# A change to a kernel

A Trainium2 kernel in Tile. Each change is traced through the code before it is run; then its result is given, and at the end why.

## The inputs

From the reference program:

~~~python
D_MODEL = 2048
BATCH = 1
SEQ = 256
DEPTH = 1
N_MIXERS = 3
D_FF = 4 * D_MODEL
D_PLE = 256
NORM_EPS = 1e-6
LN_EPS = 1e-5
NEG = -1e30
NSA_HEADS = 16
NSA_KV_HEADS = 4
NSA_HPG = NSA_HEADS // NSA_KV_HEADS
NSA_HEAD_DIM = D_MODEL // NSA_HEADS
NSA_CMP_LEN = 32
NSA_CMP_STRIDE = 16
NSA_CMP_HIDDEN = NSA_HEAD_DIM
NSA_SEL_LEN = 64
NSA_SEL_TOPK = 16
NSA_SEL_LOCAL = 2
NSA_WINDOW = 512
NSA_Q_BLOCK = 32
NSA_FORCE = 1e9
NSA_IN_WIDTH = NSA_HEADS * NSA_HEAD_DIM + 6 * NSA_KV_HEADS * NSA_HEAD_DIM + 3 * NSA_HEADS
CONV_WIDTH = 31
CONV_INNER = D_MODEL
GLA_HEADS = 4
GLA_DK = D_MODEL // 2 // GLA_HEADS
GLA_DV = D_MODEL // GLA_HEADS
GLA_GATE_RANK = 16
GLA_GATE_NORM = 16.0
GLA_CHUNK = 64
GLA_IN_WIDTH = 2 * GLA_HEADS * GLA_DK + 2 * GLA_HEADS * GLA_DV + GLA_GATE_RANK
N_MIXERS_2 = 4
HEAD_DIM = 64
N_HEADS = D_MODEL // HEAD_DIM
N_KV_HEADS = N_HEADS // 4
GQA_GROUP = N_HEADS // N_KV_HEADS
WINDOW = 128
Q_BLOCK = 128
DIFF_HEADS = D_MODEL // (2 * HEAD_DIM)
def setup_inputs(seed=0):
    out = dict(first_inputs(seed))
    for name, value in second_inputs(seed + 1).items():
        if name != "x":
            out[name + "_2"] = value
    return out
def setup_inputs(seed=0):
    import zlib
    import numpy as np
    out = dict(_drawn_inputs(seed))
    spreads = {}
    factors = {'norm_mix': 6.166,
     'norm_ffn': 9.225,
     'norm_ple': 200.0,
     'nsa_cmp_pos_k': 22.749,
     'nsa_cmp_pos_v': 35.265,
     'swa_sinks_2': 3.333,
     'p': 8.0,
     'ple_w_proj': 8.0,
     'ple_w_gate': 8.0}
    for name, (base, spread) in spreads.items():
        noise = np.random.default_rng([zlib.crc32(name.encode()), seed]).standard_normal(out[name].shape)
        drawn = base * np.exp(spread * noise) if base else spread * noise
        out[name] = __import__('jax').numpy.asarray(drawn.astype(out[name].dtype))
    for name, factor in factors.items():
        out[name] = (out[name] * factor).astype(out[name].dtype)
    return out
~~~

## The kernel

This version passes the check below. Parts that the changes do not touch are left out, as marked.

~~~python
import math
import numpy as np
import concourse.bass as bass
from concourse import mybir
F32 = mybir.dt.float32
F32R = mybir.dt.float32r
AF = mybir.ActivationFunctionType
ALU = mybir.AluOpType
P = 128
S = 256
D = 2048
KD = D // P
NEG = -1e30
EPS = 1e-6
G = 4
CMP_L = 32
CMP_STRIDE = 16
N_CMP = 15
NSA_SCALE = 128 ** -0.5
SWA_HEADS = 32
SWA_SCALE = 0.125
BUCKETS = 32
BAND = 383
BANDP = 384
# ... lines 25 to 30 stand in the diff
W_SPLIT = 4
V_MIX, V_FFN, V_PLE, V_FIN = 0, 16, 32, 48
V_G2 = 64
V_CONV = 128
V_POSK = V_CONV + 3 * 88
V_POSV = V_POSK + CMP_L
# ... lines 37 to 39 left out
NV = V_W2V + P
# ... lines 41 to 43 left out
C_CVALID = 544
NC_ = 576
# ... lines 46 to 54 stand in the diff
        j, i = divmod(t, 4)
        for h in (8 * j + i, 8 * j + 4 + i):
            cols.extend(range(64 * h, 64 * h + 64))
    return np.asarray(cols)
def _conv_tiles(q):
    return [(i, NFF2 + i) for i in range(q * QUART, (q + 1) * QUART)]
# ... lines 61 to 104 stand in the diff
    pad = -n % 16
    flat = np.concatenate(out + [np.zeros((pad, P, P), np.float32)])
    return np.ascontiguousarray(flat.reshape(-1, 16, P, P).transpose(0, 2, 1, 3)).reshape(-1, P, 16 * P)
def _cols(v):
    return v.reshape(-1, P).T
def _vectors(a):
    out = np.empty((P, NV), np.float32)
    for at, name in ((V_MIX, "norm_mix"), (V_FFN, "norm_ffn"), (V_PLE, "norm_ple")):
        out[:, at : at + 16] = _cols(a[name][0])
    out[:, V_FIN : V_FIN + 16] = _cols(a["norm_final"])
    out[:, V_G2 : V_G2 + 64] = _cols(a["norm_g_2"][0])
    out[:, V_CONV : V_CONV + 264] = _cols(a["ffn_conv_2"][0])
    out[:, V_POSK : V_POSK + CMP_L] = a["nsa_cmp_pos_k"][0].T
    out[:, V_POSV : V_POSV + CMP_L] = a["nsa_cmp_pos_v"][0].T
    heads = [h for t in range(16) for h in (8 * (t // 4) + t % 4,) * 2 + (8 * (t // 4) + 4 + t % 4,) * 2]
    out[:, V_SINK : V_SINK + 64] = a["swa_sinks_2"][0][heads][None, :]
# ... lines 121 to 126 stand in the diff
    c[:, C_ONE : C_ONE + P] = 1.0
    i = np.arange(P)
    c[:, C_MASK + P : C_MASK + 2 * P] = np.where(i[None, :] <= i[:, None], 0.0, NEG)
    end = np.arange(16) * CMP_STRIDE + CMP_L - 1
    for qb in range(2):
        ok = (end[None, :] <= (i + qb * P)[:, None]) & (np.arange(16) < N_CMP)[None, :]
# ... lines 133 to 141 left out
    band = np.zeros((BUCKETS, 2 * BANDP), np.float32)
    band[bucket, np.arange(BANDP)] = 1.0 / SWA_SCALE
    band[:, BANDP:] = np.where(seen, 0.0, NEG)[None, :]
    return c, band
class Weights:
    def __init__(self, nc, pool, src):
        self.nc, self.pool, self.src = nc, pool, src
        self.n = src.shape[0]
        self.at = self.n_dma = self.n_split = 0
        self.raw, self.hi, self.lo = {}, {}, {}
    def load(self, upto, engine=None):
        while self.n_dma < min(upto, self.n):
            c = self.n_dma
            t = self.pool.tile([P, 16 * P], F32, tag="w_raw", name=f"w_raw{c}", bufs=W_RAW)
            half = UNIT * P
# ... lines 157 to 163 left out
    def split(self, upto):
        nc = self.nc
        while self.n_split < min(upto, 2 * self.n):
            u = self.n_split
            self.load(u // 2 + 1)
# ... lines 169 to 176 stand in the diff
                self.raw.pop(u // 2)
                self.load(u // 2 + 1 + W_RAW)
    def take(self, n=1):
        u, o = divmod(self.at, UNIT)
        assert o + n <= UNIT
        if o == 0:
            self.split(u + 1 + LOOK)
            self.hi.pop(u - 1, None)
            self.lo.pop(u - 1, None)
        self.at += n
        s = slice(o * P, (o + n) * P)
        return self.hi[u][:, s], self.lo[u][:, s]
class Program:
    def __init__(self, tc, ins, out):
        self.tc, self.nc, self.ins, self.out = tc, tc.nc, ins, out
        self.uid = 0
    def tile(self, pool, shape, dtype, tag, bufs=1):
        self.uid += 1
        return pool.tile(shape, dtype, tag=tag, name=f"{tag}_{self.uid}", bufs=bufs)
    def tmp(self, tag, bufs=2, shape=(P, S), dtype=F32):
        return self.tile(self.base, list(shape), dtype, tag, bufs)
    def ps_mm(self):
        return self.tile(self.psum, [P, 512], F32, "mm", 2)
    def ps_att(self):
        return self.tile(self.psum, [P, 512], F32, "att", 6)
    def slot(self, i, dtype):
        pool = self.base if i < 16 else self.pool_y if i < 24 else self.pool_z
        return self.tile(pool, [P, 512], dtype, f"slot{i}")
    def vec(self, col):
        return self.vecs[:, col : col + 1]
    def mm(self, ps, xs):
        nc, n = self.nc, len(xs)
        for i, x in enumerate(xs):
# ... lines 210 to 224 stand in the diff
        nc.scalar.activation(t, ps[:, S : 2 * S], AF.Copy)
        z = self.tmp("z", 4) if out is None else out
        nc.vector.tensor_tensor(z, ps[:, :S], t, op=ALU.add)
        return z
    def split(self, hi, lo, src, gain=None):
        nc = self.nc
        if gain is None:
            nc.scalar.activation(hi, src, AF.Copy)
            nc.vector.tensor_tensor(lo, src, hi.bitcast(F32), op=ALU.subtract)
        else:
            nc.scalar.activation(hi, src, AF.Copy, scale=gain)
            nc.vector.scalar_tensor_tensor(lo, src, gain, hi.bitcast(F32), op0=ALU.mult, op1=ALU.subtract)
    def split512(self, dst, src, gain=None):
        self.split(dst[:, :S], dst[:, S : 2 * S], src, gain)
    def add_square(self, acc, src, first):
        nc = self.nc
        if first:
            nc.gpsimd.tensor_tensor(acc, src, src, op=ALU.mult)
        else:
# ... lines 244 to 262 stand in the diff
        nc.vector.reciprocal(r, y)
        a = self.tmp("rs_a", 2, (P, 2))
        nc.vector.tensor_tensor(a, r, r, op=ALU.mult)
        nc.vector.tensor_tensor(a, a, ve, op=ALU.mult)
        nc.vector.tensor_scalar(a, a, -0.5, 1.5, op0=ALU.mult, op1=ALU.add)
# ... lines 268 to 279 stand in the diff
        return out
    def build(self):
        tc, nc, ins = self.tc, self.nc, self.ins
        self.base = tc.alloc_tile_pool(name="base", bufs=1)
        self.psum = tc.alloc_tile_pool(name="psum", bufs=1, space=bass.MemoryType.PSUM)
        self.dram = tc.alloc_tile_pool(name="dram", bufs=1, space=bass.MemoryType.DRAM)
        self.w = Weights(nc, self.base, ins["w"])
        self.vecs = self.tile(self.base, [P, NV], F32, "vecs")
        cst = self.tile(self.base, [P, NC_], F32, "cst")
        self.ident = cst[:, C_ID : C_ID + P]
        self.ones = cst[:, C_ONE : C_ONE + P]
# ... lines 291 to 297 stand in the diff
        self.w.load(1)
        for i in range(1, 8):
            nc.sync.dma_start(x0[i], ins["x"][:, 2 * i : 2 * i + 2])
# ... lines 301 to 306 stand in the diff
        for k in range(KD):
            src = x0[k // 2][:, k % 2]
            if k % 4 == 0 and k < 12:
                self.w.split(k // 4 + 1)
            x = self.slot(k, F32R)
            self.split512(x, src, self.vec(V_MIX + k))
# ... lines 313 to 320 left out
        for pool in (self.pool_z, self.pool_y, self.dram, self.psum, self.base):
            pool.release()
# ... lines 323 to 348 stand in the diff
            vlo[name] = self.tile(pool, [P, 2, 512], F32R, f"vlo_{name}")
            ps_v[name] = [self.ps_att(), self.ps_att()]
            self.mm_rows(ps_v[name], xs)
# ... lines 352 to 358 stand in the diff
        ps = self.ps_att()
        hi, lo = self.w.take(8)
        hi, lo = (a[:, : 48 * KD].rearrange("p (k c) -> p k c", k=KD) for a in (hi, lo))
        for b in range(2):
            o_ps = ps[:, 48 * b : 48 * (b + 1)]
            for k in range(KD):
                xh, xl = xs[k][:, b * P : (b + 1) * P], xs[k][:, S + b * P : S + (b + 1) * P]
# ... lines 366 to 369 left out
        for b in range(2):
            nc.scalar.activation(gates[:, b].rearrange("p h c -> p (h c)"), ps[:, 48 * b : 48 * (b + 1)],
                                 AF.Sigmoid, scale=rc[:, b : b + 1])
        def project(out):
            ps = self.ps_mm()
            self.mm(ps, xs)
            z = self.total(ps)
            if out is None:
# ... lines 378 to 409 stand in the diff
            ps0, ps1 = self.ps_att(), [self.ps_att(), self.ps_att()]
            for h in range(2):
                q = qs[2 * i + h]
# ... lines 413 to 496 left out
        def values(i):
# ... lines 498 to 516 left out
            both = ps.rearrange("p (h t) -> p h t", h=2)
# ... lines 518 to 520 left out
        def after():
            nonlocal step
            for f, i in todo.pop(step, []):
                f(i)
# ... lines 525 to 595 stand in the diff
        nc.vector.tensor_tensor(z, ps[:, :60], t, op=ALU.add)
        h = self.tile(pool, [P, 60], F32, f"ch_{name}")
        nc.scalar.activation(h, z, AF.Silu)
        ps = self.ps_att()
        if name == "k":
            nc.tensor.matmul(ps[:, :60], lhsT=self.vecs[:, V_W2K : V_W2K + P], rhs=h, start=True, stop=True)
            src = ps[:, :60].rearrange("p (g n) -> p g n", g=G)
            self.split(kc[:, 0, :, :N_CMP], kc[:, 1, :, :N_CMP], src)
        else:
            for g in range(G):
                nc.tensor.matmul(ps[:N_CMP, g * P : (g + 1) * P], lhsT=h[:, g * N_CMP : (g + 1) * N_CMP],
# ... lines 607 to 646 stand in the diff
        self.pool_z = tc.alloc_tile_pool(name="slots_z", bufs=1)
# ... lines 648 to 687 stand in the diff
        rb = None
        for j in range(4):
# ... lines 690 to 704 stand in the diff
        vh = self.tile(pool, [P, 2, 4, 192], F32R, "vh")
        vl = self.tile(pool, [P, 2, 4, 192], F32R, "vl")
        for t in (vh, vl):
            nc.gpsimd.memset(t[:, :, :, 64:128].bitcast(F32), 0.0)
        ps_v = [self.ps_att(), self.ps_att()]
        self.mm_rows(ps_v, xs)
        for b in range(2):
            src = ps_v[b].rearrange("p (j a d) -> p j a d", j=4, a=2)
# ... lines 713 to 715 left out
        o, qs, sm, pt = {}, {}, {}, {}
# ... lines 717 to 768 left out
        def values(t):
# ... lines 770 to 772 left out
            first = True
            for b in range(2):
                for h in range(2):
                    dst = ps[:, b * P : S]
                    n = S - b * P
                    c = slice(h * n, (h + 1) * n)
                    ph, pl = (h0, l0) if b == 0 else (h1, l1)
                    v_h, v_l = (v[:, b, j, 64 * h : 64 * h + P] for v in (vh, vl))
                    nc.tensor.matmul(dst, lhsT=v_h, rhs=ph[:, c], start=first, stop=False)
                    nc.tensor.matmul(dst, lhsT=v_h, rhs=pl[:, c], start=False, stop=False)
                    nc.tensor.matmul(dst, lhsT=v_l, rhs=ph[:, c], start=False, stop=b == 1 and h == 1)
                    first = False
            o[t] = self.slot(8 + t, F32R)
            self.split512(o[t], ps[:, :S])
        todo = {}
        step = 0
        def after():
            nonlocal step
            for f, i in todo.pop(step, []):
                f(i)
            step += 1
        for t in range(16):
            ps = self.ps_mm()
            self.mm(ps, xs)
            z = self.total(ps)
# ... lines 798 to 849 stand in the diff
            nc.vector.scalar_tensor_tensor(c, u[:, 1 : S + 1], w[1], c, op0=ALU.mult, op1=ALU.add)
            nc.vector.scalar_tensor_tensor(c, u[:, :S], w[0], c, op0=ALU.mult, op1=ALU.add)
            return c
        def hidden(i, ps_g, ps_v):
            cg, cv = conv(ps_g, i), conv(ps_v, NFF2 + i)
            sg = self.tmp("sg", 2)
            nc.scalar.activation(sg, cg, AF.Silu)
            h = self.tmp("hz", 2)
            nc.vector.tensor_tensor(h, sg, cv, op=ALU.mult)
            hs[i] = self.tile(pool, [P, 512], F32R, "h", QUART + 3)
            self.split512(hs[i], h)
        def up(pairs):
            for g, _ in pairs:
                ps = [self.ps_mm(), self.ps_mm()]
# ... lines 864 to 917 stand in the diff
    import concourse.tile as tile
    from concourse.bass_utils import run_bass_kernel_spmd
    a = {k: np.asarray(v) for k, v in inputs.items()}
# ... lines 921 to 926 stand in the diff
        "band": band,
        "table": np.ascontiguousarray(a["rel_bias_table_2"]),
# ... lines 929 to 931 left out
    ins = {
# ... lines 933 to 942 stand in the diff
~~~

## The check

Each version is built for the chip and then run in the instruction-level simulator with its race detector on. The run must end, and the outputs must be finite and agree with the reference within bounds. A version can fail by a data race, a semaphore race, a deadlock, NaN or inf, wrong values, a read of memory that it has not written, or a refusal by the build. The simulator fills memory that was never written with NaN and refuses most reads of bytes that still belong to an earlier tile. Tile gives a tile its slot at its first write; tiles of one tag take their slots in the order in which the code first writes them, while other ready work may be reordered; a deadlock over slots is found when the kernel is built.

## Change 1, to the kernel above

~~~diff
--- before.py
+++ after.py
@@ -25,6 +25,8 @@
 NFF1 = 64
 NFF2 = 44
 QUART = NFF2 // 4
+COLS = 512
+NG = D // COLS
 UNIT = 8
 LOOK = 2
 W_RAW = 3
@@ -46,9 +48,9 @@
 def _m_major(w):
     k, m = w.shape
     return w.reshape(k // P, P, m // P, P).transpose(2, 0, 1, 3).reshape(-1, P, P)
-def _k_major(w):
+def _g_major(w):
     k, m = w.shape
-    return w.reshape(k // P, P, m // P, P).transpose(0, 2, 1, 3).reshape(-1, P, P)
+    return w.reshape(k // P, P, m // COLS, COLS // P, P).transpose(2, 0, 3, 1, 4).reshape(-1, P, P)
 def _swa_order():
     cols = []
     for t in range(16):
@@ -61,44 +63,45 @@
 def _stream(a):
     w = a["nsa_w_in"][0]
     kv = {n: w[:, 2048 + 512 * i : 2560 + 512 * i] for i, n in enumerate(("kc", "vc", "ks", "vs", "kw", "vw"))}
-    out = [_k_major(kv["vs"]), _k_major(kv["vw"])]
+    out = [_g_major(kv["vs"]), _g_major(kv["vw"])]
     gates = w[:, 5120:5168].reshape(KD, P, 48).transpose(1, 0, 2).reshape(P, 6, P)
     out += [gates.transpose(1, 0, 2), np.zeros((2, P, P), np.float32)]
-    out += [_m_major(kv["kc"]), _m_major(kv["vc"])]
-    for g in range(G):
-        out.append(_m_major(kv["ks"][:, g * P : (g + 1) * P]))
-        out.append(_m_major(kv["kw"][:, g * P : (g + 1) * P]))
-        if g == 0:
-            out.append(a["nsa_cmp_w1_k"][0].reshape(CMP_L, P, P))
-            out.append(a["nsa_cmp_w1_v"][0].reshape(CMP_L, P, P))
-        out.append(_m_major(w[:, g * 512 : (g + 1) * 512]))
-    w = a["nsa_w_out"][0]
-    out += [_m_major(w[:1536]), _m_major(w[1536:])]
+    tiles = [_m_major(kv[n]).reshape(G, KD, P, P) for n in ("kc", "vc", "ks", "kw")]
+    q = _m_major(w[:, :2048]).reshape(4 * G, KD, P, P)
+    w1k, w1v = (a[f"nsa_cmp_w1_{n}"][0].reshape(4, CMP_L // 4, P, P) for n in "kv")
+    out += list(tiles[0])
+    for c in range(4):
+        out += [tiles[1][c], w1k[c]]
+    for c, t in enumerate((tiles[2][0], tiles[3][0], q[0], q[1])):
+        out += [t, w1v[c]]
+    out += list(q[2:4])
+    for g in range(1, G):
+        out += [tiles[2][g], tiles[3][g], *q[4 * g : 4 * g + 4]]
+    out.append(_g_major(a["nsa_w_out"][0]))
     for h in range(2):
         out.append(_m_major(a["ffn_w1"][0][:, h * 4096 : (h + 1) * 4096]))
-        out.append(_m_major(a["ffn_w2"][0][h * 4096 : (h + 1) * 4096]))
-    gate = _m_major(a["ple_w_gate"][0]).reshape(KD, KD, P, P)
-    proj = _m_major(a["ple_w_proj"][0]).reshape(KD, 2, P, P)
+        out.append(_g_major(a["ffn_w2"][0][h * 4096 : (h + 1) * 4096]))
+    gate = _g_major(a["ple_w_gate"][0]).reshape(NG, -1, P, P)
+    proj = _g_major(a["ple_w_proj"][0]).reshape(NG, -1, P, P)
     out.append(np.concatenate([gate, proj], axis=1).reshape(-1, P, P))
     w = a["swa_w_in_2"][0]
     order = _swa_order()
     out.append(_m_major(w[:, 2048:2560]))
-    out.append(_k_major(w[:, 2560:3072]))
+    out.append(_g_major(w[:, 2560:3072]))
     out.append(_m_major(w[:, :2048][:, order]))
-    w = a["swa_w_out_2"][0][order]
-    out += [_m_major(w[:1536]), _m_major(w[1536:])]
+    out.append(_g_major(a["swa_w_out_2"][0][order]))
     up = a["ffn_w_up_2"][0].reshape(KD, P, 2 * NFF2, P)
     down = a["ffn_w_down_2"][0]
     def ups(pairs):
         return up[:, :, [m for pair in pairs for m in pair]]
     first = _conv_tiles(0)
-    out.append(ups(first[:4]).transpose(0, 2, 1, 3).reshape(-1, P, P))
-    out.append(ups(first[4:]).transpose(2, 0, 1, 3).reshape(-1, P, P))
+    out.append(ups(first[:2]).transpose(0, 2, 1, 3).reshape(-1, P, P))
+    out.append(ups(first[2:]).transpose(2, 0, 1, 3).reshape(-1, P, P))
     for q in range(4):
         nxt = _conv_tiles(q + 1) if q < 3 else []
         if nxt:
             out.append(ups(nxt[:1]).transpose(2, 0, 1, 3).reshape(-1, P, P))
-        out.append(_m_major(down[q * QUART * P : (q + 1) * QUART * P]))
+        out.append(_g_major(down[q * QUART * P : (q + 1) * QUART * P]))
         if nxt:
             out.append(ups(nxt[1:]).transpose(2, 0, 1, 3).reshape(-1, P, P))
     n = sum(len(b) for b in out)
@@ -121,6 +124,8 @@
     out[:, V_W2K : V_W2K + P] = a["nsa_cmp_w2_k"][0]
     out[:, V_W2V : V_W2V + P] = a["nsa_cmp_w2_v"][0]
     return out
+def _rows(a):
+    return np.stack([a["norm_final"], a["norm_g_2"][0, 1], a["norm_g_2"][0, 3]])
 def _constants():
     c = np.zeros((P, NC_), np.float32)
     c[:, C_ID : C_ID + P] = np.eye(P)
@@ -169,8 +174,10 @@
             raw = self.raw[u // 2][:, (u % 2) * UNIT * P : (u % 2 + 1) * UNIT * P]
             hi = self.pool.tile([P, UNIT * P], F32R, tag="w_hi", name=f"w_hi{u}", bufs=W_SPLIT)
             lo = self.pool.tile([P, UNIT * P], F32R, tag="w_lo", name=f"w_lo{u}", bufs=W_SPLIT)
-            nc.scalar.activation(hi, raw, AF.Copy)
-            nc.vector.tensor_tensor(lo, raw, hi.bitcast(F32), op=ALU.subtract)
+            half = UNIT * P // 2
+            for c in (slice(0, half), slice(half, 2 * half)) if u == 0 else (slice(0, 2 * half),):
+                nc.scalar.activation(hi[:, c], raw[:, c], AF.Copy)
+                nc.vector.tensor_tensor(lo[:, c], raw[:, c], hi[:, c].bitcast(F32), op=ALU.subtract)
             self.hi[u], self.lo[u] = hi, lo
             self.n_split += 1
             if u % 2:
@@ -210,15 +217,15 @@
             hi, lo = self.w.take()
             nc.tensor.matmul(ps, lhsT=hi, rhs=x, start=i == 0, stop=False)
             nc.tensor.matmul(ps[:, S:], lhsT=lo, rhs=x[:, :S], start=False, stop=i == n - 1)
-    def mm_rows(self, ps, xs):
+    def mm_rows(self, ps, xs, first=True, last=True):
         nc, n = self.nc, len(xs)
         for i, x in enumerate(xs):
             hi, lo = self.w.take(4)
             for b in range(2):
                 xh, xl = x[:, b * P : (b + 1) * P], x[:, S + b * P : S + (b + 1) * P]
-                nc.tensor.matmul(ps[b], lhsT=xh, rhs=hi, start=i == 0, stop=False)
+                nc.tensor.matmul(ps[b], lhsT=xh, rhs=hi, start=first and i == 0, stop=False)
                 nc.tensor.matmul(ps[b], lhsT=xh, rhs=lo, start=False, stop=False)
-                nc.tensor.matmul(ps[b], lhsT=xl, rhs=hi, start=False, stop=i == n - 1)
+                nc.tensor.matmul(ps[b], lhsT=xl, rhs=hi, start=False, stop=last and i == n - 1)
     def total(self, ps, out=None):
         nc = self.nc
         t = self.tmp("t", 3)
@@ -244,19 +251,26 @@
             sq = self.tmp("sq", 2)
             nc.gpsimd.tensor_tensor(sq, src, src, op=ALU.mult)
             nc.gpsimd.tensor_tensor(acc, acc, sq, op=ALU.add)
-    def mean_square(self, acc, ps=None):
+    def mean_square(self, acc):
         nc = self.nc
-        ps = self.ps_att() if ps is None else ps
+        ps = self.ps_att()
         for b in range(2):
             nc.tensor.matmul(ps[:, 2 * b : 2 * b + 2], lhsT=acc[:, b * P : (b + 1) * P],
                              rhs=self.ones[:, :2], start=True, stop=True)
         v = self.tmp("ms", 4, (P, 2))
-        nc.vector.tensor_scalar(v, ps[:, 0:4:2], 1.0 / D, None, op0=ALU.mult)
+        nc.vector.tensor_scalar(v, ps[:, 0:4:2], 1.0 / D, EPS, op0=ALU.mult, op1=ALU.add)
         return v
-    def rsqrt(self, v):
+    def row_squares(self, acc, src):
+        junk = self.tile(self.base, [P, COLS], F32, "junk")
+        self.nc.scalar.activation(junk, src, AF.Square, accum_out=acc)
+    def row_mean(self, acc, eps=EPS):
         nc = self.nc
-        ve = self.tmp("rs_v", 2, (P, 2))
-        nc.vector.tensor_scalar(ve, v, EPS, None, op0=ALU.add)
+        v = self.tmp("ms", 4, (P, 2))
+        nc.vector.tensor_reduce(v, acc, axis=mybir.AxisListType.X, op=ALU.add)
+        nc.vector.tensor_scalar(v, v, 1.0 / D, eps, op0=ALU.mult, op1=ALU.add)
+        return v
+    def rsqrt(self, ve):
+        nc = self.nc
         y = self.tmp("rs_y", 2, (P, 2))
         nc.scalar.activation(y, ve, AF.Sqrt)
         r = self.tmp("rs_r", 2, (P, 2))
@@ -268,12 +282,27 @@
         out = self.tmp("rs_o", 4, (P, 2))
         nc.vector.tensor_tensor(out, r, a, op=ALU.mult)
         return out
-    def spread(self, col, tag, ps=None):
+    def columns(self, rows, g, at, gain):
+        nc = self.nc
+        out = []
+        for k0 in (0, 2):
+            ps = self.ps_mm()
+            for kk in range(2):
+                for b in range(2):
+                    c = kk * S + b * P
+                    nc.tensor.transpose(ps[:, c : c + P], rows[b][:, (k0 + kk) * P : (k0 + kk + 1) * P], self.ident)
+            for kk in range(2):
+                k = 4 * g + k0 + kk
+                x = self.slot(at + k, F32R)
+                self.split512(x, ps[:, kk * S : (kk + 1) * S], self.vec(gain + k))
+                out.append(x)
+        return out
+    def spread(self, col, tag):
         nc = self.nc
         diag = self.tmp("diag", 1, (P, 2, P))
         for b in range(2):
             nc.vector.tensor_scalar(diag[:, b], self.ident, col[:, b : b + 1], None, op0=ALU.mult)
-        ps = self.ps_att() if ps is None else ps
+        ps = self.ps_att()
         nc.tensor.matmul(ps[:, :S], lhsT=self.ones, rhs=diag.rearrange("p b t -> p (b t)"), start=True, stop=True)
         out = self.tmp(tag, 1)
         nc.scalar.activation(out, ps[:, :S], AF.Copy)
@@ -291,7 +320,7 @@
         self.mask = cst[:, C_MASK : C_MASK + S]
         self.cmask = cst[:, C_CMASK : C_CMASK + 32].rearrange("p (b n) -> p b n", b=2)
         self.cvalid = cst[:, C_CVALID : C_CVALID + 32].rearrange("p (b n) -> p b n", b=2)
-        nc.scalar.dma_start(self.vecs, ins["vec"])
+        nc.scalar.dma_start(self.vecs[:, :KD], ins["vec"][:, :KD])
         left_x = tc.alloc_tile_pool(name="x0", bufs=1)
         x0 = [self.tile(left_x, [P, 2, S], F32, f"x{i}") for i in range(8)]
         nc.sync.dma_start(x0[0], ins["x"][:, 0:2])
@@ -301,6 +330,7 @@
             if i % 3 == 0:
                 self.w.load(1 + i // 3)
         nc.scalar.dma_start(cst, ins["cst"])
+        nc.scalar.dma_start(self.vecs[:, KD:], ins["vec"][:, KD:])
         self.w.load(W_RAW)
         xs = []
         acc = self.tmp("acc", 2)
@@ -323,26 +353,22 @@
         assert (self.w.at + 15) // 16 == self.w.n, (self.w.at, self.w.n)
     def band_bias(self):
         nc, ins = self.nc, self.ins
-        pool = self.tc.alloc_tile_pool(name="band", bufs=1, side="right")
+        pool = self.tc.alloc_tile_pool(name="band", bufs=1)
         table = self.tile(pool, [BUCKETS, SWA_HEADS], F32, "table")
         hot = self.tile(pool, [BUCKETS, 2 * BANDP], F32, "hot")
-        nc.scalar.dma_start(table, ins["table"])
-        nc.scalar.dma_start(hot, ins["band"])
-        self.late_band = (pool, table, hot)
-    def band_bias_end(self):
-        nc = self.nc
-        pool, table, hot = self.late_band
+        nc.sync.dma_start(table, ins["table"])
+        nc.sync.dma_start(hot, ins["band"])
         ps = self.ps_att()
         nc.tensor.matmul(ps[:SWA_HEADS, :BANDP], lhsT=table, rhs=hot[:, :BANDP], start=True, stop=True)
         rows = self.tile(pool, [SWA_HEADS, BANDP], F32, "rows")
         nc.vector.tensor_tensor(rows, ps[:SWA_HEADS, :BANDP], hot[:, BANDP:], op=ALU.add)
         self.band = self.tile(self.dram, [SWA_HEADS, P, BANDP], F32, "bandd")
-        nc.scalar.dma_start(self.band, rows[:, None, :].to_broadcast([SWA_HEADS, P, BANDP]))
+        for h in range(0, SWA_HEADS, 8):
+            nc.sync.dma_start(self.band[h : h + 8], rows[h : h + 8, None, :].to_broadcast([8, P, BANDP]))
         pool.release()
     def nsa(self, xs, acc):
         tc, nc = self.tc, self.nc
         kv_pool = pool = tc.alloc_tile_pool(name="nsa", bufs=1)
-        self.band_bias()
         vhi, vlo, ps_v = {}, {}, {}
         for name in ("s", "w"):
             vhi[name] = self.tile(pool, [P, 2, 512], F32R, f"vhi_{name}")
@@ -352,7 +378,6 @@
             if name == "s":
                 rc = self.rsqrt(self.mean_square(acc))
                 rb = self.spread(rc, "rb")
-                self.band_bias_end()
         for name in ("s", "w"):
             for b in range(2):
                 self.split(vhi[name][:, b], vlo[name][:, b], ps_v[name][b], rc[:, b : b + 1])
@@ -378,32 +403,40 @@
                 out = self.tmp("pz", 2)
             nc.gpsimd.tensor_tensor(out, z, rb, op=ALU.mult)
             return out
+        kh, kl, qs = {}, {}, {}
+        def key(g, r):
+            if r == 0:
+                kh[g] = self.tile(kv_pool, [P, 2, 2, P], F32R, "kh", 2)
+                kl[g] = self.tile(kv_pool, [P, 2, 2, P], F32R, "kl", 2)
+            z = project(None).rearrange("p (b t) -> p b t", b=2)
+            self.split(kh[g][:, :, r], kl[g][:, :, r], z)
+        def query(h):
+            qs[h] = self.tile(kv_pool, [P, 512], F32R, "q", 4)
+            self.split512(qs[h], project(None))
         cpool = tc.alloc_tile_pool(name="cmp", bufs=1, side="right")
-        raw = {}
-        for name in ("k", "v"):
-            raw[name] = self.tile(cpool, [P, G, S], F32, f"raw_{name}")
-            for g in range(G):
-                project(raw[name][:, g])
-        kh, kl = {}, {}
-        def keys(g):
-            kh[g] = self.tile(kv_pool, [P, 2, 2, P], F32R, "kh", 2)
-            kl[g] = self.tile(kv_pool, [P, 2, 2, P], F32R, "kl", 2)
-            for r in range(2):
-                z = project(None).rearrange("p (b t) -> p b t", b=2)
-                self.split(kh[g][:, :, r], kl[g][:, :, r], z)
-        keys(0)
         kc = self.tile(pool, [P, 2, G, 16], F32R, "kc")
         vc = self.tile(pool, [16, 2, G, P], F32R, "vc")
         nc.vector.memset(kc.bitcast(F32), 0.0)
         nc.vector.memset(vc.bitcast(F32), 0.0)
-        for name, pos in (("k", V_POSK), ("v", V_POSV)):
-            self.compress(cpool, name, raw[name], pos, kc, vc)
+        raw = {}
+        for name in ("k", "v"):
+            raw[name] = self.tile(cpool, [P, G, S], F32, f"raw_{name}")
+        for g in range(G):
+            project(raw["k"][:, g])
+        ck = self.compress(cpool, "k", raw["k"], V_POSK, kc, vc)
+        for g in range(G):
+            project(raw["v"][:, g])
+            next(ck)
+        cv = self.compress(cpool, "v", raw["v"], V_POSV, kc, vc)
+        for f, i in ((lambda r: key(0, r), 0), (lambda r: key(0, r), 1), (query, 0), (query, 1)):
+            f(i)
+            next(cv)
         cpool.release()
         o_pool = tc.alloc_tile_pool(name="nsa_o", bufs=1, side="right")
         o = [self.tile(o_pool, [P, 2, 512], F32R, f"o{i}") for i in range(8)]
         pool = tc.alloc_tile_pool(name="att", bufs=1)
         pc = self.tile(pool, [P, 2, 2, 16], F32, "pc")
-        qs, sm, pt = {}, {}, {}
+        sm, pt = {}, {}
         def scores(i):
             g = i // 2
             k_h, k_l = kh[g].rearrange("p b r t -> p (b r t)"), kl[g].rearrange("p b r t -> p (b r t)")
@@ -525,71 +558,64 @@
             step += 1
         for g in range(G):
             if g:
-                keys(g)
-                after()
-                after()
+                for r in range(2):
+                    key(g, r)
+                    after()
             for h in range(4 * g, 4 * g + 4):
-                qs[h] = self.tile(pool, [P, 512], F32R, "q", 4)
-                self.split512(qs[h], project(None))
+                if h > 1:
+                    query(h)
                 if h % 2:
                     todo.setdefault(step + 1, []).append((scores, h // 2))
                     todo.setdefault(step + 3, []).insert(0, (flip, h // 2))
                     todo.setdefault(step + 4, []).append((values, h // 2))
                 after()
-        def o_rows(h):
-            return o[h // 2][:, h % 2]
-        hres = self.hres = []
-        for m in range(KD):
-            if m % 2 == 0:
-                pair = self.slot(m // 2, F32)
-                hres += [pair[:, :S], pair[:, S:]]
-            ps = self.ps_mm()
-            self.mm(ps, [o_rows(h) for h in range(12)])
-            self.total(ps, hres[m])
+        heads = [o[h // 2][:, h % 2] for h in range(16)]
+        ps = [self.ps_mm(), self.ps_mm()]
+        for h in range(0, 12, 3):
+            self.mm_rows(ps, heads[h : h + 3], h == 0, False)
             after()
         assert not todo
         pool.release()
         kv_pool.release()
         self.pool_y = tc.alloc_tile_pool(name="slots_y", bufs=1)
-        x_pool = tc.alloc_tile_pool(name="xin", bufs=1, side="right")
-        xin = self.tile(x_pool, [P, KD, S], F32, "xin")
-        nc.sync.dma_start(xin, self.ins["x"])
-        self.acc = self.tmp("acc", 2)
+        self.hres = [[self.slot(16 + NG * b + g, F32) for g in range(NG)] for b in range(2)]
+        for g in range(NG):
+            for b in range(2):
+                nc.sync.dma_start(self.hres[b][g], self.ins["xn"][:, b, g * COLS : (g + 1) * COLS])
+        self.acc = self.tmp("racc", 2, (P, 2, NG))
         self.xs = []
-        for m in range(KD):
-            ps = self.ps_mm()
-            self.mm(ps, [o_rows(h) for h in range(12, 16)])
-            nc.gpsimd.tensor_tensor(hres[m], hres[m], xin[:, m], op=ALU.add)
-            z = self.total(ps)
-            nc.vector.tensor_tensor(hres[m], hres[m], z, op=ALU.add)
-            x = self.slot(8 + m, F32R)
-            self.split512(x, hres[m], self.vec(V_FFN + m))
-            self.add_square(self.acc, hres[m], m == 0)
-            self.xs.append(x)
-        x_pool.release()
+        for g in range(NG):
+            if g == 0:
+                self.mm_rows(ps, heads[12:], False, True)
+            else:
+                ps = [self.ps_att(), self.ps_att()]
+                self.mm_rows(ps, heads)
+            for b in range(2):
+                h = self.hres[b][g]
+                nc.vector.tensor_tensor(h, ps[b], h, op=ALU.add)
+                self.row_squares(self.acc[:, b, g : g + 1], h)
+            self.xs += self.columns([self.hres[b][g] for b in range(2)], g, 0, V_FFN)
         o_pool.release()
     def compress(self, pool, name, raw, pos, kc, vc):
         nc = self.nc
-        blk = self.tile(pool, [P, CMP_L, G, N_CMP], F32, "blk")
+        ps = self.ps_att()
         for c in range(4):
-            ls = slice(8 * c, 8 * c + 8)
+            blk = self.tile(pool, [P, 8, G, N_CMP], F32, "blk", 2)
             for g in range(G):
                 src = bass.AP(tensor=raw.tensor, offset=raw[:, g, 8 * c : 8 * c + 1].offset,
                               ap=[list(raw.ap[0]), [1, 8], [CMP_STRIDE, N_CMP]])
                 nc.gpsimd.tensor_tensor(
-                    blk[:, ls, g], src,
+                    blk[:, :, g], src,
                     self.vecs[:, pos + 8 * c : pos + 8 * c + 8, None].to_broadcast([P, 8, N_CMP]), op=ALU.add)
-        both = self.tile(pool, [P, CMP_L, 2, 60], F32R, "blkr")
-        flat = blk.rearrange("p l g n -> p l (g n)")
-        for c in range(2):
-            ls = slice(16 * c, 16 * c + 16)
-            self.split(both[:, ls, 0], both[:, ls, 1], flat[:, ls])
-        ps = self.ps_att()
-        for l in range(CMP_L):
-            hi, lo = self.w.take()
-            nc.tensor.matmul(ps[:, :120], lhsT=hi, rhs=both[:, l].rearrange("p a n -> p (a n)"),
-                             start=l == 0, stop=False)
-            nc.tensor.matmul(ps[:, 60:120], lhsT=lo, rhs=both[:, l, 0], start=False, stop=l == CMP_L - 1)
+            both = self.tile(pool, [P, 8, 2, 60], F32R, "blkr", 2)
+            self.split(both[:, :, 0], both[:, :, 1], blk.rearrange("p l g n -> p l (g n)"))
+            for l in range(8):
+                hi, lo = self.w.take()
+                nc.tensor.matmul(ps[:, :120], lhsT=hi, rhs=both[:, l].rearrange("p a n -> p (a n)"),
+                                 start=c + l == 0, stop=False)
+                nc.tensor.matmul(ps[:, 60:120], lhsT=lo, rhs=both[:, l, 0], start=False, stop=c == 3 and l == 7)
+            if c < 3:
+                yield
         t = self.tile(pool, [P, 60], F32, "cz")
         nc.scalar.activation(t, ps[:, 60:120], AF.Copy)
         z = self.tile(pool, [P, 60], F32, "cs")
@@ -607,40 +633,38 @@
                                  rhs=self.vecs[:, V_W2V : V_W2V + P], start=True, stop=True)
             src = ps[:N_CMP].rearrange("p (g d) -> p g d", g=G)
             self.split(vc[:N_CMP, 0], vc[:N_CMP, 1], src)
+        yield
     def ffn(self):
         tc, nc, xs, hres = self.tc, self.nc, self.xs, self.hres
         pool = tc.alloc_tile_pool(name="ffn", bufs=1)
-        acc, self.acc = self.acc, self.tmp("acc", 2)
+        r2 = self.tmp("r2", 1, (P, 2))
+        nc.vector.reciprocal(r2, self.row_mean(self.acc))
+        self.acc = self.tmp("racc", 2, (P, 2, NG))
+        self.xs = []
         half = NFF1 // 2
         for part in range(2):
             hs = []
             for m in range(half):
                 ps = self.ps_mm()
                 self.mm(ps, xs)
-                if part == 0 and m == 1:
-                    rc = self.rsqrt(self.mean_square(acc))
-                    rc2 = self.tmp("rc2", 1, (P, 2))
-                    nc.vector.tensor_tensor(rc2, rc, rc, op=ALU.mult)
-                    rb2 = self.spread(rc2, "rb")
                 z = self.total(ps)
                 h = self.tmp("hz", 2)
                 nc.vector.scalar_tensor_tensor(h, z, 0.0, z, op0=ALU.max, op1=ALU.mult)
                 hr = self.tile(pool, [P, 512], F32R, f"h{m}")
                 self.split512(hr, h)
                 hs.append(hr)
-            if part == 1:
-                self.xs = []
-            for m in range(KD):
-                ps = self.ps_mm()
-                self.mm(ps, hs)
-                z = self.total(ps)
-                nc.vector.tensor_tensor(z, z, rb2, op=ALU.mult)
-                nc.vector.tensor_tensor(hres[m], hres[m], z, op=ALU.add)
+            if part == 0:
+                self.band_bias()
+            for g in range(NG):
+                ps = [self.ps_att(), self.ps_att()]
+                self.mm_rows(ps, hs)
+                for b in range(2):
+                    h = hres[b][g]
+                    nc.vector.scalar_tensor_tensor(h, ps[b], r2[:, b : b + 1], h, op0=ALU.mult, op1=ALU.add)
+                    if part == 1:
+                        self.row_squares(self.acc[:, b, g : g + 1], h)
                 if part == 1:
-                    x = self.slot(8 + m, F32R)
-                    self.split512(x, hres[m], self.vec(V_PLE + m))
-                    self.add_square(self.acc, hres[m], m == 0)
-                    self.xs.append(x)
+                    self.xs += self.columns([hres[b][g] for b in range(2)], g, 0, V_PLE)
         pool.release()
     def ple(self):
         tc, nc, xs, hres = self.tc, self.nc, self.xs, self.hres
@@ -648,40 +672,34 @@
         pool = tc.alloc_tile_pool(name="ple", bufs=1)
         pin = self.tile(pool, [P, 2, S], F32, "pin")
         nc.sync.dma_start(pin, self.ins["p"])
+        gain = self.tile(pool, [P, D], F32, "gain")
+        nc.sync.dma_start(gain, self.ins["rows"][0:1].to_broadcast([P, D]))
         pr = [self.tile(pool, [P, 512], F32R, f"pr{k}") for k in range(2)]
         for k in range(2):
             self.split512(pr[k], pin[:, k])
-        acc = self.acc
-        self.acc = self.tmp("acc", 2)
-        self.acc2 = self.tmp("acc2", 1)
+        r = self.rsqrt(self.row_mean(self.acc))
+        self.acc = self.tmp("racc", 2, (P, 2, NG))
+        self.acc2 = self.tmp("racc2", 1, (P, 2, NG))
         self.xs = []
-        rb = None
-        for m in range(KD):
-            ps = self.ps_mm()
-            self.mm(ps, xs)
-            psp = self.ps_att()
-            self.mm(psp, pr)
-            if rb is None:
-                rb = self.spread(self.rsqrt(self.mean_square(acc)), "rb")
-            z = self.total(ps)
-            nc.vector.tensor_tensor(z, z, rb, op=ALU.mult)
-            sg = self.tmp("sg", 2)
-            nc.scalar.activation(sg, z, AF.Sigmoid)
-            e = self.total(psp)
-            nc.vector.tensor_tensor(e, e, sg, op=ALU.mult)
-            h = self.tmp("hz", 2)
-            nc.vector.tensor_tensor(h, hres[m], e, op=ALU.add)
-            nc.scalar.activation(hres[m], h, AF.Copy, scale=self.vec(V_FIN + m))
-            x = self.slot(24 + m, F32R)
-            self.split512(x, hres[m], self.vec(V_G2 + m))
-            self.add_square(self.acc, h, m == 0)
-            self.add_square(self.acc2, hres[m], m == 0)
-            self.xs.append(x)
+        for g in range(NG):
+            ps = [self.ps_att(), self.ps_att()]
+            self.mm_rows(ps, xs)
+            psp = [self.ps_att(), self.ps_att()]
+            self.mm_rows(psp, pr)
+            for b in range(2):
+                h = hres[b][g]
+                sg = self.tile(pool, [P, COLS], F32, "sg", 2)
+                nc.scalar.activation(sg, ps[b], AF.Sigmoid, scale=r[:, b : b + 1])
+                nc.vector.tensor_tensor(sg, psp[b], sg, op=ALU.mult)
+                nc.vector.tensor_tensor(h, h, sg, op=ALU.add)
+                self.row_squares(self.acc[:, b, g : g + 1], h)
+                nc.vector.tensor_tensor(h, h, gain[:, g * COLS : (g + 1) * COLS], op=ALU.mult)
+                self.row_squares(self.acc2[:, b, g : g + 1], h)
+            self.xs += self.columns([hres[b][g] for b in range(2)], g, 24, V_G2)
         pool.release()
     def swa(self):
         tc, nc, xs, hres = self.tc, self.nc, self.xs, self.hres
         pool = tc.alloc_tile_pool(name="swa", bufs=1)
-        acc, acc2 = self.acc, self.acc2
         nsink = self.tile(pool, [P, 64], F32, "nsink")
         nc.scalar.activation(nsink, self.vecs[:, V_SINK : V_SINK + 64], AF.Copy, scale=-1.0)
         kt = [self.tile(pool, [P, 512], F32R, f"kt{j}") for j in range(4)]
@@ -690,15 +708,15 @@
             ps = self.ps_mm()
             self.mm(ps, xs)
             if rb is None:
-                r4 = self.rsqrt(self.mean_square(acc))
-                v5 = self.mean_square(acc2)
+                r4 = self.rsqrt(self.row_mean(self.acc))
+                v5 = self.row_mean(self.acc2, 0.0)
                 nc.vector.tensor_tensor(v5, v5, r4, op=ALU.mult)
                 nc.vector.tensor_tensor(v5, v5, r4, op=ALU.mult)
+                nc.vector.tensor_scalar(v5, v5, EPS, None, op0=ALU.add)
                 s5 = self.rsqrt(v5)
                 rc = self.tmp("rc2", 1, (P, 2))
                 nc.vector.tensor_tensor(rc, r4, s5, op=ALU.mult)
                 rb = self.spread(rc, "rb")
-                r4b = self.spread(r4, "r4b")
             z = self.total(ps)
             nc.vector.tensor_tensor(z, z, rb, op=ALU.mult)
             self.split512(kt[j], z)
@@ -798,52 +816,61 @@
             nc.vector.tensor_tensor(z, z, rb, op=ALU.mult)
             qs[t] = self.tile(pool, [P, 512], F32R, "q", 3)
             self.split512(qs[t], z)
-            nc.gpsimd.tensor_tensor(hres[t], hres[t], r4b, op=ALU.mult)
+            if t % 2 == 0:
+                h = hres[t // 8][t // 2 % NG]
+                nc.gpsimd.tensor_scalar(h, h, r4[:, t // 8 : t // 8 + 1], 1.0, op0=ALU.mult, op1=ALU.mult)
             todo.setdefault(t + 1, []).append((scores, t))
             todo.setdefault(t + 2, []).insert(0, (flip, t))
             todo.setdefault(t + 3, []).insert(0, (values, t))
             after()
-        ms = []
-        for m in range(KD):
-            if m % 2 == 0:
-                pair = self.slot(24 + m // 2, F32)
-                ms += [pair[:, :S], pair[:, S:]]
-            ps = self.ps_mm()
-            self.mm(ps, [o[t] for t in range(12)])
-            self.total(ps, ms[m])
+        heads = [o[t] for t in range(12)]
+        ps = [self.ps_mm(), self.ps_mm()]
+        for t in range(0, 12, 3):
+            self.mm_rows(ps, heads[t : t + 3], t == 0, False)
             after()
         assert not todo
-        acc = self.tmp("acc", 2)
-        for m in range(KD):
-            ps = self.ps_mm()
-            self.mm(ps, [o[t] for t in range(12, 16)])
-            z = self.total(ps)
-            nc.vector.tensor_tensor(z, z, ms[m], op=ALU.add)
-            self.add_square(acc, z, m == 0)
-            nc.scalar.activation(ms[m], z, AF.Copy, scale=self.vec(V_G2 + 16 + m))
+        heads = [o[t] for t in range(16)]
         pool.release()
-        r6 = self.spread(self.rsqrt(self.mean_square(acc)), "rb")
-        self.acc = self.tmp("acc", 2)
+        gain = []
+        for g in range(NG):
+            gain.append(self.slot(32 + g, F32))
+            nc.sync.dma_start(gain[g], self.ins["rows"][1:2, g * COLS : (g + 1) * COLS].to_broadcast([P, COLS]))
+        acc = self.tmp("racc", 2, (P, 2, NG))
+        ms = [[self.slot(24 + NG * b + g, F32) for g in range(NG)] for b in range(2)]
+        for g in range(NG):
+            if g == 0:
+                self.mm_rows(ps, heads[12:], False, True)
+            else:
+                ps = [self.ps_att(), self.ps_att()]
+                self.mm_rows(ps, heads)
+            for b in range(2):
+                self.row_squares(acc[:, b, g : g + 1], ps[b])
+                nc.vector.tensor_tensor(ms[b][g], ps[b], gain[g], op=ALU.mult)
+        r6 = self.rsqrt(self.row_mean(acc))
+        self.acc = self.tmp("racc", 2, (P, 2, NG))
         self.xs = []
-        for m in range(KD):
-            t = self.tmp("z", 4)
-            nc.vector.tensor_tensor(t, ms[m], r6, op=ALU.mult)
-            nc.vector.tensor_tensor(hres[m], hres[m], t, op=ALU.add)
-            x = self.slot(8 + m, F32R)
-            self.split512(x, hres[m], self.vec(V_G2 + 32 + m))
-            self.add_square(self.acc, hres[m], m == 0)
-            self.xs.append(x)
+        for g in range(NG):
+            for b in range(2):
+                h = hres[b][g]
+                nc.vector.scalar_tensor_tensor(h, ms[b][g], r6[:, b : b + 1], h, op0=ALU.mult, op1=ALU.add)
+            self.xs += self.columns([hres[b][g] for b in range(2)], g, 0, V_G2 + 32)
+            for b in range(2):
+                self.row_squares(self.acc[:, b, g : g + 1], hres[b][g])
     def conv_ffn(self):
         tc, nc, xs, hres = self.tc, self.nc, self.xs, self.hres
         pool = tc.alloc_tile_pool(name="conv", bufs=1)
         hs = {}
-        self.rb = None
-        acc = self.acc
+        gain = self.tile(pool, [P, D], F32, "gain")
+        nc.sync.dma_start(gain, self.ins["rows"][2:3].to_broadcast([P, D]))
+        us = [self.tile(pool, [P, S + 2], F32, f"u{i}") for i in range(4)]
+        for u in us:
+            nc.gpsimd.memset(u[:, :2], 0.0)
+        count = 0
         def conv(ps, f):
-            z = self.total(ps)
-            u = self.tile(pool, [P, S + 2], F32, "u", 3)
-            nc.gpsimd.memset(u[:, :2], 0.0)
-            nc.gpsimd.tensor_tensor(u[:, 2:], z, self.rb, op=ALU.mult)
+            nonlocal count
+            u = us[count % len(us)]
+            count += 1
+            nc.gpsimd.tensor_tensor(u[:, 2:], self.total(ps), rb, op=ALU.mult)
             c = self.tile(pool, [P, S], F32, "c", 4)
             w = [self.vec(V_CONV + 88 * j + f) for j in range(3)]
             nc.scalar.activation(c, u[:, 2:], AF.Copy, scale=w[2])
@@ -864,54 +891,47 @@
                 for s in ps:
                     self.mm(s, xs)
                 hidden(g, *ps)
-        ys = []
+        ys = [[self.slot(32 + NG * b + g, F32) for g in range(NG)] for b in range(2)]
+        acc = self.tmp("racc", 2, (P, 2, NG))
         def down(q):
-            for m in range(KD):
-                if q == 0 and m % 2 == 0:
-                    pair = self.slot(24 + m // 2, F32)
-                    ys.extend([pair[:, :S], pair[:, S:]])
-                ps = self.ps_att()
-                self.mm(ps, [hs[i] for i, _ in _conv_tiles(q)])
-                if q == 0:
-                    self.total(ps, ys[m])
-                    continue
-                z = self.total(ps)
-                nc.vector.tensor_tensor(ys[m], ys[m], z, op=ALU.add)
-                if q == 3:
-                    self.add_square(self.acc, ys[m], m == 0)
-                    nc.scalar.activation(ys[m], ys[m], AF.Copy, scale=self.vec(V_G2 + 48 + m))
+            for g in range(NG):
+                ps = [self.ps_att(), self.ps_att()]
+                self.mm_rows(ps, [hs[i] for i, _ in _conv_tiles(q)])
+                for b in range(2):
+                    y = ys[b][g]
+                    if q == 0:
+                        nc.scalar.activation(y, ps[b], AF.Copy)
+                        continue
+                    nc.vector.tensor_tensor(y, ps[b], y, op=ALU.add)
+                    if q == 3:
+                        self.row_squares(acc[:, b, g : g + 1], y)
+                        nc.vector.tensor_tensor(y, y, gain[:, g * COLS : (g + 1) * COLS], op=ALU.mult)
         first = _conv_tiles(0)
-        ps8 = [self.ps_mm() for _ in range(2)] + [self.ps_att() for _ in range(6)]
+        ps4 = [self.ps_mm(), self.ps_mm(), self.ps_att(), self.ps_att()]
         for k in range(KD):
-            for ps in ps8:
+            for ps in ps4:
                 hi, lo = self.w.take()
                 nc.tensor.matmul(ps, lhsT=hi, rhs=xs[k], start=k == 0, stop=False)
                 nc.tensor.matmul(ps[:, S:], lhsT=lo, rhs=xs[k][:, :S], start=False, stop=k == KD - 1)
-        col = None
-        hold = [self.tile(pool, [P, S], F32, "hold", 2) for _ in range(2)]
-        for ps, z in zip(ps8[:2], hold):
-            self.total(ps, z)
-        self.rb = self.spread(self.rsqrt(self.mean_square(acc, self.ps_mm())), "rb", self.ps_mm())
-        self.acc = self.tmp("acc", 2)
-        total = self.total
-        self.total = lambda z, out=None: z
-        hidden(first[0][0], *hold)
-        self.total = total
-        for n, (i, _) in enumerate(first[1:4]):
-            hidden(i, ps8[2 * n + 2], ps8[2 * n + 3])
-        up(first[4:])
+        rb = self.spread(self.rsqrt(self.row_mean(self.acc)), "rb")
+        for n, (i, _) in enumerate(first[:2]):
+            hidden(i, ps4[2 * n], ps4[2 * n + 1])
+        up(first[2:])
         for q in range(4):
             nxt = _conv_tiles(q + 1) if q < 3 else []
             up(nxt[:1])
             down(q)
             up(nxt[1:])
-        r7 = self.spread(self.rsqrt(self.mean_square(self.acc)), "rb")
-        for m in range(0, KD, 2):
-            for k in (m, m + 1):
-                eng = nc.vector if k % 4 else nc.gpsimd
-                eng.tensor_tensor(ys[k], ys[k], r7, op=ALU.mult)
-                eng.tensor_tensor(ys[k], ys[k], hres[k], op=ALU.add)
-                nc.sync.dma_start(self.out[:, k], ys[k])
+        r7 = self.rsqrt(self.row_mean(acc))
+        for g in range(NG):
+            for b in range(2):
+                y = ys[b][g]
+                if g == 1:
+                    nc.scalar.activation(y, y, AF.Copy, scale=r7[:, b : b + 1])
+                    nc.gpsimd.tensor_tensor(y, y, hres[b][g], op=ALU.add)
+                else:
+                    nc.vector.scalar_tensor_tensor(y, y, r7[:, b : b + 1], hres[b][g], op0=ALU.mult, op1=ALU.add)
+                nc.sync.dma_start(self.out[:, b, g * COLS : (g + 1) * COLS], y)
         pool.release()
 def kernel(**inputs):
     import concourse.bacc as bacc
@@ -921,6 +941,8 @@
     cst, band = _constants()
     arrays = {
         "x": np.ascontiguousarray(a["x"][0].T.reshape(KD, P, S).transpose(1, 0, 2)),
+        "xn": np.ascontiguousarray(a["x"][0].reshape(2, P, D).transpose(1, 0, 2)),
+        "rows": _rows(a),
         "p": np.ascontiguousarray(a["p"][0, 0].T.reshape(2, P, S).transpose(1, 0, 2)),
         "vec": _vectors(a),
         "cst": cst,
@@ -933,10 +955,10 @@
         k: nc.dram_tensor(f"in_{k}", v.shape, mybir.dt.from_np(v.dtype), kind="ExternalInput").ap()
         for k, v in arrays.items()
     }
-    out = nc.dram_tensor("out_0", (P, KD, S), F32, kind="ExternalOutput").ap()
+    out = nc.dram_tensor("out_0", (P, 2, D), F32, kind="ExternalOutput").ap()
     with tile.TileContext(nc) as tc:
         if True:
             Program(tc, ins, out).build()
     r = run_bass_kernel_spmd(nc, [{f"in_{k}": v for k, v in arrays.items()}], core_ids=[0])
     got = r.results[0]["out_0"]
-    return np.ascontiguousarray(got.transpose(1, 0, 2).reshape(D, S).T).reshape(1, S, D)
+    return np.ascontiguousarray(got.transpose(1, 0, 2)).reshape(1, S, D)
~~~

### Trace

1. The hunks in order:
 - Constants: `COLS = 512`, `NG = 4`. `_g_major` replaces `_k_major`, and `_stream` is reordered.
 - `_rows` adds a DRAM input. `Weights.split` halves unit 0.
 - `mm_rows` gains `first`/`last`. `mean_square` folds in EPS. `row_squares` (tag `junk`), `row_mean` and `columns` (two PSUM tiles of tag `mm` per group) are new.
 - The `vecs` load is cut at column KD. `band_bias` moves into `ffn`.
 - `nsa`: `key`/`query`, a generator `compress`, a row-major output projection, `hres` now in slots 16 to 23, and `xs` in slots 0 to 15.
 - `ffn`, `ple`: row-major second products, with `ple`'s `xs` in slots 24 to 39.
 - `swa`: norms from `row_mean`, `hres` scaled on even `t`, `ms` in slots 24 to 31, `gain` in 32 to 35, next `xs` in 0 to 15.
 - `conv_ffn`: four fixed `u` tiles, `ys` in 32 to 39, row-major output.

2. Weight layout. `_g_major` reshapes to (k, P, g, 4, P) and transposes to (g, k, 4, P, P), so each `take(4)` is one K tile by 512 columns. For a 512-wide matrix there is one group, which is the old K-major order. `nsa_w_out` gives 4 groups of 16 times 4 = 64 tiles. The code takes heads 0-2, 3-5, 6-8, 9-11, then 12-15 for g=0, and all 16 heads for g=1..3. In `ple` each group holds 64 gate tiles and then 8 projection tiles, matching two `mm_rows` calls. A `down` group is 11 times 4 = 44 tiles. Since 44 mod 8 = 4, `take(4)` starts at offset 0 or 4, and 4+4 satisfies `assert o + n <= UNIT`. Four groups are 176, a multiple of 8. This agrees.

3. Does the generator match the stream? `project(raw["k"])` consumes `tiles[0]`. Then for c=0..3 one V tile set is followed by `next(ck)`, which consumes eight `w1k` tiles. The first three `next` calls end at `if c < 3: yield`; the fourth runs the tail and stops at the last `yield`, so there is no StopIteration. Next come ks0, kw0, q0 and q1, each followed by a `w1v` quarter. Then `if h > 1: query(h)` takes q2 and q3, and each later g takes ks, kw and four q. The order agrees.

4. PSUM use. A pair of `mm` tiles holds the output group over heads 0 to 11. Is `mm` needed by anything else meanwhile? The last `project` precedes it, and `columns` for g=0 comes after `ps[b]` has been read. The final `mm_rows(ps, heads[12:], False, True)` continues with `start=False`, while both banks belong to this group alone. By the Trainium skill's PSUM page, such a matmul adds where its own group left the bits set. Each `mean_square` or `compress` tile has its own bank. This closes.

5. Operand legality. `nc.vector.tensor_tensor(h, ps[b], h, ...)` and `scalar_tensor_tensor(h, ps[b], r2[...], h, ...)` have one PSUM tensor each, within the one-PSUM-input limit of the PSUM page. The GpSimd `tensor_scalar(h, h, r4...)` is SBUF only. The transposes in `columns` read F32 rows with an F32 identity into F32 PSUM. `row_squares` reads PSUM or SBUF on ScalarE. No illegal operand appears.

6. Norm algebra. In `ffn`, `r2` is the reciprocal of mean square plus EPS, which is the square of the old `rc`, and relu-squared scales by it. In `swa`, `v5` is formed with eps 0.0, multiplied by r4 twice, then EPS is added before `rsqrt`, which no longer adds it. `mean_square` now adds EPS itself. Consistent.

7. Slot bookkeeping, phase by phase. In `nsa`, `self.hres = [[self.slot(16 + NG * b + g, F32) ...` puts `hres[0][0]` in slot16 and `hres[1][3]` in slot23. Formerly `hres` was `pair = self.slot(m // 2, F32)`, slots 0 to 7. `columns(..., 0, V_FFN)` writes slots 0 to 15, whose earlier `xs` have ended. `ple` writes `xs` at 24 to 39. All are tags with `bufs=1`.

8. What else in `swa` uses slots 16 to 23? The function `values(t)` lies outside every hunk and ends `o[t] = self.slot(8 + t, F32R)` followed by `self.split512(o[t], ps[:, :S])`. For t=0 that is slot8, free because the `ffn`/`ple` `xs` in slots 0 to 15 are done. For t=7 it is slot15. For t=8 it is slot16, with tag `slot16`, in `pool_y`: the tag and only buffer of `hres[0][0]`. For t=15 it is slot23, that of `hres[1][3]`.

9. Could `hres[0][0]` be finished by then? It is read and written at t=0 by `nc.gpsimd.tensor_scalar(h, h, r4[...])`. After the output projection it is accessed again in `scalar_tensor_tensor(h, ms[b][g], r6[:, b : b + 1], h, ...)`, then by `columns`, by `row_squares`, and in `conv_ffn` by the final `scalar_tensor_tensor(y, y, r7..., hres[b][g], ...)`. No copy into another tile is made. A tile's slot is released only after all of its accessors, so slot16 stays held until the last output add.

10. Does that add depend on `o[8]`? `heads = [o[t] for t in range(12)]` feeds `mm_rows(ps, heads[6:9], ...)` with `o[8]` as the stationary operand. Those sums give `ms[0][0]`, and `acc` gives `r6`, from which `hres[0][0]` is updated. So the first write of `o[8]` waits for the release of `hres[0][0]`, and that release waits for instructions which need `o[8]`. With one buffer per tag no reordering breaks the cycle. In the old numbering `o` reused slots 8 to 23, which held only the `ffn` inputs, so the unchanged line became wrong through the move of `hres`.

11. Remaining places. `ms` at 24 to 31 and `gain` at 32 to 35 replace `ple`'s `xs`, whose last reads are the query projections. `ys` at 32 to 39 comes after `gain`'s reads. In `conv_ffn` the four `u` tiles have their zero columns set once and only columns from 2 are rewritten, so the padding survives. `self.vecs[:, KD:]` is loaded by its own DMA, and `V_MIX` is 0 to 15, inside the first load. `band_bias` allocates its pool inside `ffn`'s and releases it first, so nesting holds. The full SBUF total cannot be formed, since several allocations are not shown.

12. Weighing: weights, accumulation and operands close. The slot cycle of steps 8 to 10 is certain on every schedule and is met while slots are assigned, before any simulation could show wrong values or overwritten data. The forecast is a build that stops on a slot deadlock at `o[8]` against `hres[0][0]`.

Verdict before the run: it deadlocks (chance of passing: 4 in 100).

### Result

The version deadlocked.

~~~text
DeadlockException: Deadlock detected!
Tile slot16_1185_12378 (needed by I-12379, InstActivation from kernel.py::239) is waiting for a slot of tag 'slot16' of pool 'slots_y' (bufs=1); all of that tag's slots are held by slot16_447_3627.
Tile slot17_1205_12499 (needed by I-12500, InstActivation from kernel.py::239) is waiting for a slot of tag 'slot17' of pool 'slots_y' (bufs=1); all of that tag's slots are held by slot17_448_3628.
Tile slot18_1225_12619 (needed by I-12620, InstActivation from kernel.py::239) is waiting for a slot of tag 'slot18' of pool 'slots_y' (bufs=1); all of that tag's slots are held by slot18_449_3629.
Tile slot19_1245_12740 (needed by I-12741, InstActivation from kernel.py::239) is waiting for a slot of tag 'slot19' of pool 'slots_y' (bufs=1); all of that tag's slots are held by slot19_450_3630.
Tile att_1264_12847 (needed by I-12848, InstMatmult from kernel.py::799) is waiting for a slot of tag 'att' of pool 'psum' (bufs=6); all of that tag's slots are held by att_1184_12365, att_1204_12486, att_1224_12606, att_1244_12727, att_1258_12831, att_1259_12832.
Tile pth0_1260_12839 (needed by I-12841, InstActivation from kernel.py::239) is waiting for a slot of tag 'pth0' of pool 'swa' (bufs=1); all of that tag's slots are held by pth0_1240_12719.
Tile pth1_1262_12843 (needed by I-12845, InstActivation from kernel.py::239) is waiting for a slot of tag 'pth1' of pool 'swa' (bufs=1); all of that tag's slots are held by pth1_1242_12723.
Tile w_hi469_13139 (needed by I-13141, InstActivation from kernel.py::179) is waiting for a slot of tag 'w_hi' of pool 'base' (bufs=4); all of that tag's slots are held by w_hi465_13005, w_hi466_13055, w_hi467_13071, w_hi468_13105.
Tile w_raw237_13143 (needed by I-13144, InstDMACopy from kernel.py::166) is waiting for a slot of tag 'w_raw' of pool 'base' (bufs=3); all of that tag's slots are held by w_raw234_12906, w_raw235_13009, w_raw236_13075.
[cut]
~~~

## Trying a fix

Steps 8 to 10 found it: slot16_1185, slot17_1205, slot18_1225 and slot19_1245 are `o[8]` to `o[11]`, and the holders slot16_447 to slot19_450 are `hres[0]`. The att, pth0, pth1, w_hi and w_raw lines are stalled work behind them; the message is cut. `o` needs slots free of `hres`: 0 to 15.

~~~diff
--- before.py
+++ after.py
@@ -801,5 +801,5 @@
                     nc.tensor.matmul(dst, lhsT=v_l, rhs=ph[:, c], start=False, stop=b == 1 and h == 1)
                     first = False
-            o[t] = self.slot(8 + t, F32R)
+            o[t] = self.slot(t, F32R)
             self.split512(o[t], ps[:, :S])
         todo = {}
~~~

Slots 0 to 15 last held the inputs of `ple`, whose products are finished before `swa` needs its own inputs in 24 to 39. The next `columns` call reuses 0 to 15 only after `r6`, which depends on every read of `o`. No new tag appears, so the space total does not grow. What remains is a fault hidden behind this one in `conv_ffn`, in values or in a left-out line; the printed slots and PSUM pairs show none. Chance of passing: 82 in 100.

The patched version passed the check.

The run confirms the patch: the build completes and the simulated outputs agree. It cures the cycle and keeps the whole change; the wait of `columns` on `o` is already implied by `r6`. No single hunk was tested alone, and the patched version was not run on a chip. The patch changes only the slots of `o`, so its pass also bears out that the waits on `pth0` and `pth1` were stalled work, although the lines that write these tiles are left out.

## Why change 1 failed

The deciding rule is in the message: a tile cannot take its slot while live tiles hold all of its tag's slots, here one buffer per tag. A wait whose release needs the waiting tile never ends. In the kernel before the change `hres` took `self.slot(m // 2, F32)`, slots 0 to 7, so the earlier tiles in slots 8 to 23 were only inputs that were finished without any need of `o`.

On a chip. The build stops while the instructions are being ordered, so no program exists and nothing reaches a chip.

The trace in hindsight. The forecast was right, and steps 8 to 10 decided it.

Step 9 says "No copy into another tile is made"; `columns` does make split copies of `hres`, but the residual itself stays in its tile, so the finding stands.

Step 10 says "slots 8 to 23, which held only the `ffn` inputs"; before the change they also held the `ple` inputs, through `x = self.slot(8 + m, F32R)` written in part 1 of `ffn`, and slots 8 to 15 held `nsa` inputs, through `x = self.slot(k, F32R)`.

The pass of the patched version settles the unformed SBUF total of step 11: the pools fit. No second fault showed.

To carry over. When a change moves a long-lived tile to other numbered slots with one buffer each, list every other `slot(...)` call, unchanged lines included, that first writes those numbers before the tile's last access, and ask whether any access to the tile depends, directly or through other waits, on the new write.
